# A change to a kernel

A Trainium2 kernel in Tile for eight cores. Each change is traced through the code before it is run; then its result is given, and at the end why.

## The inputs

From the reference program:

~~~python
D_MODEL = 1024
BATCH = 1
SEQ = 512
DEPTH = 1
RWKV_HEAD_DIM = 64
RWKV_HEADS = D_MODEL // (2 * RWKV_HEAD_DIM)
RWKV_WIDTH = RWKV_HEADS * RWKV_HEAD_DIM
DECAY_LORA = 64
ICLR_LORA = 64
GATE_LORA = 128
GN_EPS = 64e-5
N_DIR = 2
DA_HEAD_DIM = 64
DA_HEADS = D_MODEL // (4 * DA_HEAD_DIM)
DA_V_DIM = 2 * DA_HEAD_DIM
DA_QK_WIDTH = DA_HEADS * 2 * DA_HEAD_DIM
DA_V_WIDTH = DA_HEADS * DA_V_DIM
SUBLN_EPS = 1e-5
Q_BLOCK = 128
ROPE_THETA = 500000.0
ROPE_DIM = DA_HEAD_DIM // 4
D_FF = 4 * D_MODEL
PLE_DIM = 256
N_BRANCH = 2
RMS_EPS = 1e-6
RWKV_COLS = 3 * RWKV_WIDTH + N_DIR * DECAY_LORA + N_DIR * ICLR_LORA + GATE_LORA
DA_COLS = 2 * DA_QK_WIDTH + DA_V_WIDTH
GATE_COLS = N_BRANCH * D_MODEL
IN_COLS = RWKV_COLS + DA_COLS + GATE_COLS
kernel_name = "hybrid_rwkv7_diffattn_gated_encoder"
~~~

The reference program's inputs, by name, type and shape, before any split over the cores:

~~~text
x: bfloat16 [1, 512, 1024]
p: bfloat16 [1, 1, 512, 256]
norm_mix: bfloat16 [1, 1024]
w_in: bfloat16 [1, 1024, 5504]
shift_mu_prev: bfloat16 [1, 1920]
shift_mu_next: bfloat16 [1, 1920]
rwkv_w0: bfloat16 [1, 2, 512]
rwkv_w2: bfloat16 [1, 2, 64, 512]
rwkv_a0: bfloat16 [1, 2, 512]
rwkv_a2: bfloat16 [1, 2, 64, 512]
rwkv_g2: bfloat16 [1, 128, 512]
rwkv_k_k: bfloat16 [1, 512]
rwkv_k_a: bfloat16 [1, 512]
rwkv_r_k: bfloat16 [1, 8, 64]
rwkv_ln_w: bfloat16 [1, 512]
rwkv_ln_b: bfloat16 [1, 512]
rwkv_w_o: bfloat16 [1, 512, 1024]
da_lq1: bfloat16 [1, 64]
da_lk1: bfloat16 [1, 64]
da_lq2: bfloat16 [1, 64]
da_lk2: bfloat16 [1, 64]
da_subln_w: bfloat16 [1, 128]
da_w_o: bfloat16 [1, 512, 1024]
w_out: bfloat16 [1, 1024, 1024]
norm_ffn: bfloat16 [1, 1024]
w_ff1: bfloat16 [1, 1024, 4096]
w_ff2: bfloat16 [1, 4096, 1024]
norm_ple: bfloat16 [1, 1024]
w_ple_gate: bfloat16 [1, 1024, 1024]
w_ple_proj: bfloat16 [1, 256, 1024]
norm_final: bfloat16 [1024]
~~~

## The kernel

This version passes the check below. Parts that the changes do not touch are left out, as marked.

~~~python
import math
import numpy as np
import ml_dtypes
from concourse import mybir
import concourse.bass as bass
ALU = mybir.AluOpType
AF = mybir.ActivationFunctionType
BF = mybir.dt.bfloat16
F32 = mybir.dt.float32
ALL = ("core_a", "core_b", "hbm")
G8 = [list(range(8))]
def input_shard_spec():
# ... lines 13 to 27 left out
def _consts():
    b16 = ml_dtypes.bfloat16
    ident = np.eye(128, dtype=np.float32)
# ... lines 31 to 33 left out
    S, T = s[:, None], t[None, :]
# ... lines 35 to 39 left out
    for l in (1, 2, 4, 8, 16, 32):
        same = (S // (2 * l)) == (T // (2 * l))
        lo = same & ((S // l) % 2 == 1) & ((T // l) % 2 == 0)
        hi = same & ((S // l) % 2 == 0) & ((T // l) % 2 == 1)
        lv.append(np.where(D == 0, lo, hi))
        lvt.append(np.where(D == 0, hi, lo))
    ml = np.concatenate(lv, axis=1).astype(np.float32)
    mlt1 = lvt[0].astype(np.float32)
    eye2 = (S == T).astype(np.float32)
    blk = (d[:, None] == d[None, :]).astype(np.float32)
    rot = np.zeros((128, 128), np.float32)
# ... lines 51 to 63 left out
    one = np.ones((128, 128), np.float32)
    pieces = dict(ident=ident, m4=m4, ml=ml, mlt1=mlt1, eye2=eye2, blk=blk, rotT=rot.T, cosT=cosT, sinT=sinT, one=one)
    offs, cur, arrs = {}, 0, []
    for k, a in pieces.items():
        offs[k] = (cur, a.shape[1])
        cur += a.shape[1]
        arrs.append(a)
    big = np.concatenate(arrs, axis=1).astype(b16)
    scanm = np.ones((128, 512), np.float32)
    scanm[:64, 0::64] = 0.0
    scanm[64:, 63::64] = 0.0
    return big, offs, scanm.astype(b16)
def kernel(tc, ins, outs):
    nc = tc.nc
    PE, V, A, P, SP = nc.tensor, nc.vector, nc.scalar, nc.gpsimd, nc.sync
    ds = bass.ds
    pid = nc.partition_id()
    big, offs, scanm_np = _consts()
    big_d = nc.inline_tensor(big)
# ... lines 83 to 205 stand in the diff
            out = []
            for j, col in enumerate((c0[:, C0[nm]:C0[nm] + 1], pc[:, MUP[nm]:MUP[nm] + 1], pc[:, MUN[nm]:MUN[nm] + 1])):
                t = T(f"dg_{nm}{j}", [128, 128])
                V.tensor_scalar(t[:], (ident if base is None else base[:]), col, None, op0=ALU.mult)
                out.append(t)
            return out
# ... lines 212 to 220 stand in the diff
        V.memset(m128[:], 1.0 / 128)
        hT = T("hT", [128, 8, 512])
        ss = T("ss", [128, 4], F32)
        rs = T("rs", [128, 4], F32)
        junk = T("junk", [128, 1024])
        for tt in range(4):
# ... lines 227 to 246 stand in the diff
            return u
        def shift(u, mats, M=128, K=128, tag="r"):
            ps = PS(tag)
            for j, o in enumerate((1, 0, 2)):
                PE.matmul(ps[0:M, :], mats[j][0:K, 0:M], u[0:K, o:o + 512], start=(j == 0), stop=(j == 2))
            return ps
# ... lines 253 to 263 stand in the diff
        V.tensor_tensor_scan(I_[0:64, :], scanm[0:64, :], lw[0:64, :], 0.0, op0=ALU.mult, op1=ALU.add)
        V.tensor_tensor_scan(I_[64:128, ::-1], scanm[64:128, ::-1], lw[64:128, ::-1], 0.0, op0=ALU.mult, op1=ALU.add)
        Ex = T("Ex", [128, 512], F32)
        V.tensor_tensor(Ex[:], I_[:], lw[:], op=ALU.subtract)
# ... lines 268 to 274 stand in the diff
        V.tensor_scalar(kf[:], tha[:], hp[:, 2:3], hp[:, 3:4], op0=ALU.mult, op1=ALU.add)
        e1 = T("e1", [128, 512])
        e2 = T("e2", [128, 512])
        e3 = T("e3", [128, 512])
        A.activation(e2[:], Ex[:], AF.Exp)
        A.activation(e3[:], I_[:], AF.Exp, scale=-1.0)
        A.activation(e1[:], I_[:], AF.Exp)
        WC = T("WC", [128, 8], F32)
        A.activation(WC[0:64, :], I_[0:64, 63::64], AF.Exp)
        A.activation(WC[64:128, ::-1], I_[64:128, 0::64], AF.Exp)
# ... lines 285 to 291 stand in the diff
        gT = T("gT", [64, 512])
# ... lines 293 to 311 stand in the diff
        A.copy(rT[:], ps[:])
        u_v = padded("u_v", proj(lambda k: w_v[:, k, :], "r", 64), 64)
        ps = shift(u_v, dg["v"], 64, 64)
        vT = T("vT", [64, 512])
        A.copy(vT[:], ps[0:64, :])
        ZR = T("ZR", [128, 8, 2, 64])
        def ch(t):
            return t[:].rearrange("p (n c) -> p n c", n=8)
        V.tensor_tensor(ZR[:, :, 0, :], ch(kkn), ch(e2), op=ALU.mult)
        V.tensor_tensor(ZR[:, :, 1, :], ch(rT), ch(e1), op=ALU.mult)
        nbt = T("nbt", [128, 512])
        V.tensor_tensor(nbt[:], kkn[:], na[:], op=ALU.mult)
        V.tensor_tensor(nbt[:], nbt[:], e3[:], op=ALU.mult)
        kt = T("kt", [128, 512])
        V.tensor_tensor(kt[:], kd[:], e3[:], op=ALU.mult)
        prk = T("prk", [128, 512])
        V.tensor_tensor(prk[:], rT[:], kd[:], op=ALU.mult)
        ps = PS("r")
# ... lines 330 to 335 stand in the diff
                    yield n, d * 64, d * 64 + 64
        AM = T("AM", [128, 8, 4, 64])
        for q in range(4):
            ps = PS("r")
            pv = ps[:].rearrange("p (n c) -> p n c", n=2)
            for j in range(2):
                n = q * 2 + j
                for lo, hi in ((0, 64), (64, 128)):
                    rhs = ZR[lo:hi, n].rearrange("p a b -> p (a b)")
                    PE.matmul(pv[lo:hi, j, 0:128], nbt[lo:hi, n * 64:n * 64 + 64], rhs, start=True, stop=True)
                    PE.matmul(pv[lo:hi, j, 128:256], kt[lo:hi, n * 64:n * 64 + 64], rhs, start=True, stop=True)
            V.tensor_tensor(AM[:, q * 2:q * 2 + 2].rearrange("p n a b -> p n (a b)"), pv,
                            C["m4"].unsqueeze(1).to_broadcast([128, 2, 256]), op=ALU.mult)
        def bc(c, n=8):
            return c.unsqueeze(1).to_broadcast([128, n, 64])
        eye = C["eye2"]
        ps = PS("r")
        for n, lo, hi in each():
            PE.matmul(ps[lo:hi, n * 64:n * 64 + 64], ZR[lo:hi, n, 0, :], nbt[lo:hi, n * 64:n * 64 + 64], start=True, stop=True)
        Tm = T("Tm", [128, 8, 64])
        Um = T("Um", [128, 8, 64])
        V.tensor_tensor(Tm[:], ch(ps), bc(C["ml"][:, 0:64]), op=ALU.mult)
        V.tensor_tensor(Tm[:], Tm[:], bc(eye), op=ALU.add)
        V.tensor_tensor(Um[:], AM[:, :, 0, :], bc(C["mlt1"]), op=ALU.mult)
        V.tensor_tensor(Um[:], Um[:], bc(eye), op=ALU.add)
        def to_tok(name, src, tag="r"):
            ps = PS(tag, (128, 512), BF)
            for n, lo, hi in each():
                PE.transpose(ps[lo:hi, n * 64:n * 64 + 64], src(n, lo, hi), ident[lo:hi, lo:hi])
            t = T(name, [128, 8, 64])
            A.copy(t[:].rearrange("p n c -> p (n c)"), ps[:])
            return t
        ZV = T("ZV", [128, 8, 2, 64])
        ps = PS("r", (128, 512), BF)
        for n in range(8):
            for lo, hi in ((0, 64), (64, 128)):
                PE.transpose(ps[lo:hi, n * 64:n * 64 + 64], vT[:, n * 64:n * 64 + 64], ident[0:64, 0:64])
        Vt = T("Vt", [128, 8, 64])
        A.copy(Vt[:].rearrange("p n c -> p (n c)"), ps[:])
        ps = PS("r", (128, 512), BF)
        for n, lo, hi in each():
            PE.transpose(ps[lo:hi, n * 64:n * 64 + 64], ZR[lo:hi, n, 0, :], ident[lo:hi, lo:hi])
        A.copy(ZV[:, :, 0, :], ch(ps))
        ps = PS("r")
        for n, lo, hi in each():
            PE.matmul(ps[lo:hi, n * 64:n * 64 + 64], AM[lo:hi, n, 2, :], Vt[lo:hi, n, :], start=True, stop=True)
# ... lines 382 to 413 stand in the diff
        psq = PS("r")
        psh = PS("r")
        for n, lo, hi in each():
            PE.matmul(psg[lo:hi, n * 64:n * 64 + 64], ZU[lo:hi, n, 0, :], NBt[lo:hi, n, :], start=True, stop=True)
        GT = T("GT", [128, 8, 64])
        V.tensor_tensor(GT[:], ch(psg), bc(eye), op=ALU.add)
        for n, lo, hi in each():
            PE.matmul(psh[lo:hi, n * 64:n * 64 + 64], NBt[lo:hi, n, :], ZU[lo:hi, n, 1, :], start=True, stop=False)
            PE.matmul(psh[lo:hi, n * 64:n * 64 + 64], KTt[lo:hi, n, :], Vt[lo:hi, n, :], start=False, stop=True)
        H = T("H", [128, 8, 64])
        A.copy(H[:].rearrange("p n c -> p (n c)"), psh[:])
        for n, lo, hi in each():
            PE.matmul(psq[lo:hi, n * 64:n * 64 + 64], ZU[lo:hi, n, 0, :], AM[lo:hi, n, 1, :], start=True, stop=True)
        QT = T("QT", [128, 8, 64])
        V.tensor_tensor(QT[:], ch(psq), ZR[:, :, 1, :], op=ALU.add)
        Pst = T("Pst", [128, 8, 64])
        V.memset(Pst[0:64, 0, :], 0.0)
        V.memset(Pst[64:128, 7, :], 0.0)
        for i in range(7):
            ps = PS("r")
            for lo, hi, n in ((0, 64, i), (64, 128, 7 - i)):
                if i > 0:
# ... lines 436 to 442 stand in the diff
            PE.matmul(o, ZU[:, n, 1, :], AM[:, n, 1, :], start=True, stop=False)
            PE.matmul(o, Vt[:, n, :], AM[:, n, 3, :], start=False, stop=False)
# ... lines 445 to 467 stand in the diff
        ps = PS("o")
        PE.matmul(ps[:], C["rotT"], qk[:], start=True, stop=True)
        t1 = T("t1", [128, 512])
        t2 = T("t2", [128, 512])
        V.tensor_tensor(t1[:], qk[:], C["cosT"], op=ALU.mult)
        V.tensor_tensor(t2[:], ps[:], C["sinT"], op=ALU.mult)
        qr = T("qr", [64, 512])
        kr = T("kr", [64, 512])
        V.tensor_tensor(qr[:], t1[0:64, :], t2[0:64, :], op=ALU.add)
        V.tensor_tensor(kr[:], t1[64:128, :], t2[64:128, :], op=ALU.add)
        vd = T("vd", [128, 4, 128])
        ps = PS("o")
        for tt in range(4):
            for k in range(8):
                PE.matmul(ps[:, tt * 128:tt * 128 + 128], hT[:, k, tt * 128:tt * 128 + 128], w_dv[:, k, :],
                          start=(k == 0), stop=(k == 7))
        A.copy(vd[:].rearrange("p a b -> p (a b)"), ps[:])
        PTs = T("PTs", [128, 4, 512])
        for qt in range(4):
            ps = PS("o")
            PE.matmul(ps[:], qr[:, qt * 128:qt * 128 + 128], kr[:], start=True, stop=True)
# ... lines 489 to 495 stand in the diff
            V.tensor_scalar(pe[:], pe[:], sm[:], None, op0=ALU.mult)
            ps = PS("o", (128, 512), BF)
            for kt_ in range(4):
                PE.transpose(ps[:, kt_ * 128:kt_ * 128 + 128], pe[:, kt_ * 128:kt_ * 128 + 128], ident)
            V.tensor_copy(PTs[:, :, qt * 128:qt * 128 + 128], ps[:].rearrange("p (a b) -> p a b", a=4))
        ps = PS("o")
        for kt_ in range(4):
            PE.matmul(ps[:], vd[:, kt_, :], PTs[:, kt_, :], start=(kt_ == 0), stop=(kt_ == 3))
        oT = T("oT", [128, 512])
        A.copy(oT[:], ps[:])
        def a2a(name, src, shape):
            t = T(name, shape)
            with tc.collective(replica_groups=G8, shared_outs=[t[:]], sems=1) as cc:
                (r,) = cc.sems
                inc = cc.remote_dma_broadcast_einops(t[:], src, remote_sem=r, rearrange="R p S f -> S p R f")
                cc.wait_inc(r, inc, acquire=[t[:]])
            return t
        def ag(name, src, shape):
            t = T(name, shape)
            with tc.collective(replica_groups=G8, shared_outs=[t[:]], sems=1) as cc:
                (r,) = cc.sems
                inc = cc.remote_dma_broadcast_einops(t[:], src, remote_sem=r, repeat="R p f -> S p R f")
                cc.wait_inc(r, inc, acquire=[t[:]])
            return t
        w_pg = wload("w_pg", 1024, src=ins["w_ple_gate"][0].rearrange("(k p) f -> p k f", p=128))
        hO = T("hO", [128, 8, 64])
        V.tensor_copy(hO[:], hT[:, :, ds(pid * 64, 64)])
        gates = T("gates", [128, 16, 64])
        for hf in range(2):
            ps = PS("o")
            for m in range(8):
                for k in range(8):
# ... lines 528 to 534 stand in the diff
            PE.transpose(ps[:, k * 64:k * 64 + 64], x_own[:, k * 128:k * 128 + 128], ident[0:64, 0:64])
        xT = T("xT", [128, 512], F32)
        A.copy(xT[:], ps[:])
        ps = PS("o", (128, 128), BF)
        for k in range(2):
            PE.transpose(ps[:, k * 64:k * 64 + 64], p_own[:, k * 128:k * 128 + 128], ident[0:64, 0:64])
        pT = T("pT", [128, 128])
        A.copy(pT[:], ps[:])
        ps = PS("o")
# ... lines 544 to 547 left out
        pph = T("pph", [128, 512], F32)
        V.tensor_scalar(pph[:], ps[:], 0.5, None, op0=ALU.mult)
        lt = T("lt", [128, 2, 64], F32)
        ls = T("ls", [128, 4], F32)
        V.tensor_tensor(lt[:], lam4[:, 0::2, :], lam4[:, 1::2, :], op=ALU.mult)
        V.reduce_sum(ls[:, 0:2], lt[:], axis=mybir.AxisListType.X)
        A.activation(ls[:, 0:2], ls[:, 0:2], AF.Exp)
        V.tensor_tensor(ls[:, 2:3], ls[:, 1:2], ls[:, 0:1], op=ALU.subtract)
        V.tensor_scalar(ls[:, 3:4], ls[:, 2:3], -0.2, None, op0=ALU.add)
        w_ff = T("w_ff", [128, 8192])
        w_f1 = w_ff[:, 0:4096].rearrange("p (k f) -> p k f", k=8)
# ... lines 559 to 564 stand in the diff
        oq = T("oq", [128, 256])
        odf = od[:].rearrange("p a b -> p (a b)")
        V.tensor_tensor(oq[:], odf, odf, op=ALU.mult)
# ... lines 568 to 574 stand in the diff
        ps = PS("o")
        for m in range(8):
            for k in range(4):
                PE.matmul(ps[:, m * 64:m * 64 + 64], w_do[:, k, m * 128:m * 128 + 128], on[:, k, :], start=(k == 0), stop=(k == 3))
        mb = T("mb", [128, 512])
        V.tensor_tensor(mb[:], ps[:], gates[:, 8:16].rearrange("p m t -> p (m t)"), op=ALU.mult)
        yR = a2a("yR", yo[:].rearrange("p (s f) -> p s f", s=8), [64, 8, 64])
# ... lines 582 to 584 left out
        ps = PS("r")
        for m in range(8):
            for k in range(4):
                PE.matmul(ps[:, m * 64:m * 64 + 64], w_ro[:, k, m * 128:m * 128 + 128], yP[:, k, :], start=(k == 0), stop=(k == 3))
        mg = T("mg", [128, 512])
        V.tensor_tensor(mg[:], ps[:], gates[:, 0:8].rearrange("p m t -> p (m t)"), op=ALU.mult)
        V.tensor_tensor(mg[:], mg[:], mb[:], op=ALU.add)
        def small_mm(w, rhs):
            ps = PS("r")
            for m in range(8):
                for k in range(8):
# ... lines 596 to 620 stand in the diff
            ps = PS("r")
            for k in range(8):
                PE.matmul(ps[:].rearrange("p (r t) -> p r t", r=8), w_f1[:, k, m * 128:m * 128 + 128], hAv[:, :, k, :],
# ... lines 624 to 657 stand in the diff
~~~

## The check

Each version is built for the chip and then run in the instruction-level simulator with its race detector on. The run must end, and the outputs must be finite and agree with the reference within bounds. A version can fail by a data race, a semaphore race, a deadlock, NaN or inf, wrong values, a read of memory that it has not written, or a refusal by the build. The simulator fills memory that was never written with NaN and refuses most reads of bytes that still belong to an earlier tile. Tile gives a tile its slot at its first write; tiles of one tag take their slots in the order in which the code first writes them, while other ready work may be reordered; a deadlock over slots is found when the kernel is built.

## Change 1, to the kernel above

~~~diff
--- before.py
+++ after.py
@@ -83,123 +83,149 @@
     scanm_d = nc.inline_tensor(scanm_np)
     CE = math.exp(-0.5)
     with tc.sbuf_pool(name="sb", bufs=1) as sb, tc.psum_pool(name="ps", bufs=1) as pp:
-        TAGS = {"x_sb": ("s0", 1), "hA": ("s0", 1), "fR": ("s0", 1), "hT": ("s1", 1), "f2": ("s1", 1),
-                "w_gt": ("s2", 1), "w_ff": ("s2", 1), "w_rw": ("s6", 1), "w_pg": ("s6", 1), "w_out": ("s7", 1), "fin": ("s7", 1),
-                "f1": ("s4", 1), "AM": ("s4", 1), "PTs": ("s5", 1), "oo": ("s5", 1)}
-        for tag, n, names in (
-            ("xn", 2, "xn0 xn1 xn2 xn3"), ("tf", 5, "thw lw Ex ssk lnv n1_xg n2_xg n3_xg tg x3"),
-            ("X", 2, "X1 X2 X3 X4 X5"), ("Tm", 2, "Tm Tm1 Tm2 Tm3 Tm4"), ("Um", 2, "Um Um1 Um2 Um3 Um4 Um5"),
-            ("u", 3, "u_wd u_ad u_gd u_k u_r u_v"), ("pe", 2, "pe0 pe1 pe2 pe3"), ("nsq", 1, "n1_sq n2_sq n3_sq"),
-            ("nh", 2, "n1_h n2_h n3_h"),
-            ("tb", 11, "twd tha na kf sgd sqk rkk kd e1 e2 e3 kkn rT prk t1 t2 qk yb dv dq rv oq lno"),
-        ):
-            for nm in names.split():
-                TAGS[nm] = (tag, n)
-        def T(name, shape, dt=BF):
-            if name in TAGS:
-                return sb.tile(shape, dt, name=name, tag=TAGS[name][0], bufs=TAGS[name][1])
-            return sb.tile(shape, dt, name=name)
+        TAGS = {"x_sb": "s0", "hA": "s0", "fR": "s0", "hT": "s1", "f2": "s1", "w_gt": "s2", "w_ff": "s2",
+                "w_rw": "s6", "w_pg": "s6", "w_out": "s7", "fin": "s7", "fR1": "s0",
+                "thw": "b0", "lnv": "b0", "x1": "b0",
+                "lw": "b1", "x2": "b1",
+                "I_": "b2", "x3": "b2",
+                "Ex": "b3", "tg": "b3",
+                "junk": "b4", "oo": "b4",
+                "twd": "d0", "x1g": "d0",
+                "tha": "d1", "n1_sq": "d1",
+                "na": "d2", "x2g": "d2",
+                "kf": "d3", "n2_sq": "d3",
+                "sqk": "d4", "sq3": "d4",
+                "dgk": "d5", "x3g": "d5",
+                "kT": "d6", "mg": "d6",
+                "warm": "d7", "mb": "d7",
+                "prk": "d8", "dq": "d8",
+                "e1": "d9", "yb": "d9",
+                "e2": "d10", "rv": "d10",
+                "e3": "d11", "yo": "d11",
+                "AM": "f0", "f1": "f0",
+                "PTs": "f1_", "fR0": "f1_",
+                "t1": "t1", "lno": "t1",
+                "t2": "t2", "oR": "t2",}
+        ROT = {"Xr": 4, "Tmr": 4, "Umr": 4, "pe": 2, "xn": 2, "u": 4}
+        def T(name, shape, dt=BF, rot=None):
+            if rot:
+                return sb.tile(shape, dt, name=name, tag=rot, bufs=ROT[rot])
+            return sb.tile(shape, dt, name=name, tag=TAGS.get(name, name))
         def PS(tag, shape=(128, 512), dt=F32):
             return pp.tile(list(shape), dt, name="ps_" + tag, tag=tag, bufs={"r": 5, "o": 3}[tag])
+        def nosync(after, before):
+            tc.add_manual_dep(after.ins, before.ins.name,
+                              mybir.DependencyInfo(mybir.DependencyClass.NoSync, mybir.DependencyReason.DATA), reason="order")
+        tanhs = []
+        def ld(dst, src, eng=SP):
+            return eng.dma_start(out=dst, in_=src)
+        warm = T("warm", [128, 512])
+        V.memset(warm[:], 0.0)
+        psw = PS("o")
+        for i in range(12):
+            PE.matmul(psw[:], warm[:, 0:128], warm[:], start=True, stop=True)
         x_sb = T("x_sb", [128, 4, 1024])
         xv = ins["x"][0].rearrange("(t p) f -> p t f", p=128)
-        for tt in range(4):
-            SP.dma_start(out=x_sb[:, tt, :], in_=xv[:, tt, :])
         cst = T("cst", [128, big.shape[1]])
-        A.dma_start(out=cst[:], in_=big_d[:, :])
-        C = {k: cst[:, o:o + n] for k, (o, n) in offs.items()}
-        ident = C["ident"]
-        prow = T("prow", [64, 128])
-        V.memset(prow[:], 0.0)
-        def rows(r, n, src, c0=0, c1=128):
-            A.dma_start(out=prow[r:r + n, c0:c1], in_=src)
-        rows(0, 8, ins["norm_mix"][0].rearrange("(a b) -> a b", b=128))
+        pa = T("pa", [40, 128])
+        pb = T("pb", [16, 64])
+        w_rw = T("w_rw", [128, 8, 960])
+        w_lora, w_gd, w_v = w_rw[:, :, 0:256], w_rw[:, :, 256:384], w_rw[:, :, 384:448]
+        w_k, w_r, w_qk, w_dv = w_rw[:, :, 448:576], w_rw[:, :, 576:704], w_rw[:, :, 704:832], w_rw[:, :, 832:960]
+        wv = ins["w_in"][0].rearrange("(k p) f -> p k f", p=128)
         mup, mun = ins["shift_mu_prev"], ins["shift_mu_next"]
-        rows(32, 3, mup[0, 1536:1920].rearrange("(a b) -> a b", b=128))
-        rows(35, 3, mun[0, 1536:1920].rearrange("(a b) -> a b", b=128))
-        for dup in (0, 64):
-            rows(38, 3, mup[0, 0:1536].rearrange("(a b) -> a b", b=512)[:, ds(pid * 64, 64)], dup, dup + 64)
-            rows(41, 3, mun[0, 0:1536].rearrange("(a b) -> a b", b=512)[:, ds(pid * 64, 64)], dup, dup + 64)
-            rows(46, 1, ins["rwkv_k_k"][0:1, :], dup, dup + 64)
-            rows(47, 1, ins["rwkv_k_a"][0:1, :], dup, dup + 64)
-            rows(48, 1, ins["rwkv_r_k"][0, 0:1, :], dup, dup + 64)
-            rows(49, 1, ins["rwkv_ln_w"][0:1, :], dup, dup + 64)
-            rows(50, 1, ins["rwkv_ln_b"][0:1, :], dup, dup + 64)
-            rows(44, 1, ins["rwkv_w0"][0, dup // 64:dup // 64 + 1, :], dup, dup + 64)
-            rows(45, 1, ins["rwkv_a0"][0, dup // 64:dup // 64 + 1, :], dup, dup + 64)
-        rows(51, 1, ins["da_subln_w"][0:1, :])
-        rows(8, 8, ins["norm_ffn"][0].rearrange("(a b) -> a b", b=128))
-        rows(16, 8, ins["norm_ple"][0].rearrange("(a b) -> a b", b=128))
-        rows(24, 8, ins["norm_final"].rearrange("(a b) -> a b", b=128))
-        wv = ins["w_in"][0].rearrange("(k p) f -> p k f", p=128)
-        def wload(name, cols, k=8, eng=SP, src=None):
-            t = T(name, [128, k, cols])
-            eng.dma_start(out=t[:], in_=src)
-            return t
-        w_rw = T("w_rw", [128, 8, 1024])
-        w_lora, w_gd, w_v = w_rw[:, :, 0:256], w_rw[:, :, 256:384], w_rw[:, :, 384:448]
-        w_k, w_r, w_qk, w_dv = (w_rw[:, :, o:o + 128] for o in (448, 576, 704, 832))
-        def ld(dst, src):
-            SP.dma_start(out=dst, in_=src)
-        ld(w_lora, wv[:, :, 1536:1792])
-        for dup in (0, 64):
-            ld(w_k[:, :, dup:dup + 64], wv[:, :, ds(pid * 64 + 512, 64)])
-        ld(w_v, wv[:, :, ds(pid * 64 + 1024, 64)])
-        for dup in (0, 64):
-            ld(w_r[:, :, dup:dup + 64], wv[:, :, ds(pid * 64, 64)])
-        ld(w_gd, wv[:, :, 1792:1920])
+        ld(x_sb[:, 0, :], xv[:, 0, :])
+        ld(cst[:, 0:128], big_d[:, 0:128], A)
+        ld(pa[0:8, :], ins["norm_mix"][0].rearrange("(a b) -> a b", b=128), A)
+        ld(x_sb[:, 1, :], xv[:, 1, :])
+        ld(x_sb[:, 2, :], xv[:, 2, :])
+        ld(x_sb[:, 3, :], xv[:, 3, :])
+        ld(pa[8:11, :], mup[0, 1536:1920].rearrange("(a b) -> a b", b=128), P)
+        ld(pa[11:14, :], mun[0, 1536:1920].rearrange("(a b) -> a b", b=128), P)
+        ld(pb[0:3, :], mup[0, 0:1536].rearrange("(a b) -> a b", b=512)[:, ds(pid * 64, 64)], P)
+        ld(pb[3:6, :], mun[0, 0:1536].rearrange("(a b) -> a b", b=512)[:, ds(pid * 64, 64)], P)
+        ld(pb[6:8, :], ins["rwkv_w0"][0], P)
+        ld(pb[8:10, :], ins["rwkv_a0"][0], P)
         w2b = T("w2b", [128, 128])
         a2b = T("a2b", [128, 128])
         V.memset(w2b[:], 0.0)
         V.memset(a2b[:], 0.0)
+        ld(w_lora, wv[:, :, 1536:1792])
         for d in range(2):
             o = d * 64
-            P.dma_start(out=w2b[o:o + 64, o:o + 64], in_=ins["rwkv_w2"][0, d])
-            P.dma_start(out=a2b[o:o + 64, o:o + 64], in_=ins["rwkv_a2"][0, d])
+            ld(w2b[o:o + 64, o:o + 64], ins["rwkv_w2"][0, d], P)
+            ld(a2b[o:o + 64, o:o + 64], ins["rwkv_a2"][0, d], P)
+        for dup in (0, 64):
+            ld(w_k[:, :, dup:dup + 64], wv[:, :, ds(pid * 64 + 512, 64)])
+        for i, nme in enumerate(("rwkv_k_k", "rwkv_k_a", "rwkv_ln_w", "rwkv_ln_b")):
+            ld(pb[10 + i:11 + i, :], ins[nme][0:1, :], P)
+        ld(pb[14:15, :], ins["rwkv_r_k"][0, 0:1, :], P)
+        ld(pa[14:15, :], ins["da_subln_w"][0:1, :], P)
+        scanm = T("scanm", [128, 512])
+        ld(scanm[:], scanm_d[:, :])
+        for dup in (0, 64):
+            ld(w_r[:, :, dup:dup + 64], wv[:, :, ds(pid * 64, 64)])
+        ld(w_v, wv[:, :, ds(pid * 64 + 1024, 64)])
+        ld(cst[:, 128:], big_d[:, 128:])
+        ld(w_gd, wv[:, :, 1792:1920])
         g2 = T("g2", [128, 64])
-        P.dma_start(out=g2[:], in_=ins["rwkv_g2"][0])
-        scanm = T("scanm", [128, 512])
-        P.dma_start(out=scanm[:], in_=scanm_d[:, :])
-        lam4 = T("lam4", [128, 4, 64])
-        for i, nme in enumerate(("da_lq1", "da_lk1", "da_lq2", "da_lk2")):
-            P.dma_start(out=lam4[:, i, :], in_=ins[nme][0:1, :].to_broadcast([128, 64]))
+        ld(g2[:], ins["rwkv_g2"][0], P)
         head = pid // 2
-        comp = pid % 2
         ld(w_qk[:, :, 0:64], wv[:, :, ds(pid * 64 + 1920, 64)])
         ld(w_qk[:, :, 64:128], wv[:, :, ds(pid * 64 + 2432, 64)])
         ld(w_dv, wv[:, :, ds(head * 128 + 2944, 128)])
+        for i, nme in enumerate(("norm_ffn", "norm_ple")):
+            ld(pa[15 + 8 * i:23 + 8 * i, :], ins[nme][0].rearrange("(a b) -> a b", b=128), P)
+        ld(pa[31:39, :], ins["norm_final"].rearrange("(a b) -> a b", b=128), P)
+        lam4 = T("lam4", [128, 4, 64])
+        for i, nme in enumerate(("da_lq1", "da_lk1", "da_lq2", "da_lk2")):
+            ld(lam4[:, i, :], ins[nme][0:1, :].to_broadcast([128, 64]), P)
         x_own = T("x_own", [64, 1024])
-        SP.dma_start(out=x_own[:], in_=ins["x"][0, ds(pid * 64, 64), :])
+        ld(x_own[:], ins["x"][0, ds(pid * 64, 64), :])
         p_own = T("p_own", [64, 256])
-        SP.dma_start(out=p_own[:], in_=ins["p"][0, 0])
+        ld(p_own[:], ins["p"][0, 0])
         w_gt = T("w_gt", [128, 8, 2048])
         for q in range(4):
-            SP.dma_start(out=w_gt[:, :, q * 512:(q + 1) * 512], in_=wv[:, :, 3456 + q * 512:3456 + (q + 1) * 512])
+            ld(w_gt[:, :, q * 512:(q + 1) * 512], wv[:, :, 3456 + q * 512:3456 + (q + 1) * 512])
+        def wload(name, cols, k=8, src=None):
+            t = T(name, [128, k, cols])
+            ld(t[:], src)
+            return t
         w_pp = wload("w_pp", 1024, 2, src=ins["w_ple_proj"][0].rearrange("(k p) f -> p k f", p=128))
         w_do = wload("w_do", 1024, 4, src=ins["da_w_o"][0].rearrange("(k p) f -> p k f", p=128))
         w_ro = wload("w_ro", 1024, 4, src=ins["rwkv_w_o"][0].rearrange("(k p) f -> p k f", p=128))
         w_out = wload("w_out", 1024, src=ins["w_out"][0].rearrange("(k p) f -> p k f", p=128))
-        ps = PS("o", (128, 64), BF)
-        PE.transpose(ps[:, 0:64], prow[:], ident[0:64, 0:64])
-        pc = T("pc", [128, 64], F32)
-        V.tensor_copy(pc[:], ps[:, 0:64])
-        MUP = {"wd": 32, "ad": 33, "gd": 34, "r": 38, "k": 39, "v": 40}
-        MUN = {"wd": 35, "ad": 36, "gd": 37, "r": 41, "k": 42, "v": 43}
+        C = {k: cst[:, o:o + n] for k, (o, n) in offs.items()}
+        ident = C["ident"]
+        ps = PS("o", (128, 8), BF)
+        PE.transpose(ps[:], pa[0:8, :], ident[0:8, 0:8])
+        gmix = T("gmix", [128, 8], F32)
+        V.tensor_copy(gmix[:], ps[:])
+        ps = PS("o", (128, 56), BF)
+        PE.transpose(ps[:, 0:40], pa[0:40, :], ident[0:40, 0:40])
+        PE.transpose(ps[0:64, 40:56], pb[:], ident[0:16, 0:16])
+        PE.transpose(ps[64:128, 40:56], pb[:], ident[0:16, 0:16])
+        pc = T("pc", [128, 56], F32)
+        V.tensor_copy(pc[:], ps[:])
+        MUP = {"wd": 8, "ad": 9, "gd": 10, "r": 40, "k": 41, "v": 42}
+        MUN = {"wd": 11, "ad": 12, "gd": 13, "r": 43, "k": 44, "v": 45}
+        KK, KA, LNW, LNB, RK, SUB, GF, GP, GO = 50, 51, 52, 53, 54, 14, 15, 23, 31
         c0 = T("c0", [128, 12], F32)
-        V.tensor_tensor(c0[:, 0:3], pc[:, 32:35], pc[:, 35:38], op=ALU.add)
-        V.tensor_tensor(c0[:, 3:6], pc[:, 38:41], pc[:, 41:44], op=ALU.add)
+        V.tensor_tensor(c0[:, 0:3], pc[:, 8:11], pc[:, 11:14], op=ALU.add)
+        V.tensor_tensor(c0[:, 3:6], pc[:, 40:43], pc[:, 43:46], op=ALU.add)
         V.tensor_scalar(c0[:, 0:6], c0[:, 0:6], -1.0, 1.0, op0=ALU.mult, op1=ALU.add)
         C0 = {"wd": 0, "ad": 1, "gd": 2, "r": 3, "k": 4, "v": 5}
         hp = T("hp", [128, 8], F32)
-        V.tensor_scalar(hp[:, 0:2], pc[:, 44:46], 0.5, None, op0=ALU.mult)
-        V.tensor_scalar(hp[:, 2:3], pc[:, 47:48], 0.5, None, op0=ALU.mult)
-        V.tensor_scalar(hp[:, 3:4], pc[:, 47:48], -0.5, 1.0, op0=ALU.mult, op1=ALU.add)
-        V.tensor_scalar(hp[:, 4:5], pc[:, 51:52], 0.8, None, op0=ALU.mult)
-        V.memset(hp[:, 5:6], 10.0 * math.log(2.0))
-        V.memset(hp[:, 6:7], 64e-5)
-        V.memset(hp[:, 7:8], 1e-6)
-        eps2 = T("eps2", [128, 1], F32)
-        V.memset(eps2[:], 1e-5)
+        for j, base in ((0, 46), (1, 48)):
+            V.tensor_scalar(hp[0:64, j:j + 1], pc[0:64, base:base + 1], 0.5, None, op0=ALU.mult)
+            V.tensor_scalar(hp[64:128, j:j + 1], pc[64:128, base + 1:base + 2], 0.5, None, op0=ALU.mult)
+        V.tensor_scalar(hp[:, 2:3], pc[:, KA:KA + 1], 0.5, None, op0=ALU.mult)
+        V.tensor_scalar(hp[:, 3:4], pc[:, KA:KA + 1], -0.5, 1.0, op0=ALU.mult, op1=ALU.add)
+        V.tensor_scalar(hp[:, 4:5], pc[:, SUB:SUB + 1], 0.8, None, op0=ALU.mult)
+        epsc = T("epsc", [128, 4], F32)
+        V.memset(epsc[:, 0:1], 64e-5)
+        V.memset(epsc[:, 1:2], 1e-6)
+        V.memset(epsc[:, 2:3], 1e-5)
         nhalf = T("nhalf", [128, 4], F32)
         V.memset(nhalf[:], -0.5)
         def diag3(nm, base=None):
@@ -212,9 +238,11 @@
         dg = {nm: diag3(nm) for nm in ("wd", "k", "r", "v", "gd")}
         dg["ad"] = diag3("ad", a2b)
         rkw = T("rkw", [128, 64])
-        V.tensor_scalar(rkw[:], C["one"][:, 0:64], pc[:, 48:49], None, op0=ALU.mult)
+        V.tensor_scalar(rkw[:], C["one"][:, 0:64], pc[:, RK:RK + 1], None, op0=ALU.mult)
         m64 = T("m64", [64, 64])
         V.memset(m64[:], 1.0 / 64)
+        cen = T("cen", [64, 64])
+        V.tensor_tensor(cen[:], ident[0:64, 0:64], m64[:], op=ALU.subtract)
         m1024 = T("m1024", [128, 128])
         V.memset(m1024[:], 1.0 / 1024)
         m128 = T("m128", [128, 128])
@@ -227,20 +255,20 @@
             A.activation(junk[:], x_sb[:, tt, :], AF.Square, accum_out=ss[:, tt:tt + 1])
             V.tensor_scalar(ss[:, tt:tt + 1], ss[:, tt:tt + 1], 1.0 / 1024, 1e-6, op0=ALU.mult, op1=ALU.add)
             P.tensor_tensor(rs[:, tt:tt + 1], ss[:, tt:tt + 1], nhalf[:, 0:1], op=ALU.pow)
-            xn = T(f"xn{tt}", [128, 1024])
+            xn = T(f"xn{tt}", [128, 1024], rot="xn")
             V.tensor_scalar(xn[:], x_sb[:, tt, :], rs[:, tt:tt + 1], None, op0=ALU.mult)
             ps = PS("r", (128, 1024), BF)
             for k in range(8):
                 PE.transpose(ps[:, k * 128:(k + 1) * 128], xn[:, k * 128:(k + 1) * 128], ident)
             V.tensor_tensor(hT[:, :, tt * 128:(tt + 1) * 128], ps[:].rearrange("p (k f) -> p k f", k=8),
-                            pc[:, 0:8].unsqueeze(2).to_broadcast([128, 8, 128]), op=ALU.mult)
+                            gmix[:].unsqueeze(2).to_broadcast([128, 8, 128]), op=ALU.mult)
         def proj(w, tag, M=128):
             ps = PS(tag)
             for k in range(8):
                 PE.matmul(ps[0:M, :], w(k), hT[:, k, :], start=(k == 0), stop=(k == 7))
             return ps
         def padded(name, ps, M=128):
-            u = T(name, [128, 514])
+            u = T(name, [128, 514], rot="u")
             V.memset(u[0:M, 0:1], 0.0)
             V.memset(u[0:M, 513:514], 0.0)
             A.copy(u[0:M, 1:513], ps[0:M, :])
@@ -253,11 +281,11 @@
         u_wd = padded("u_wd", proj(lambda k: w_lora[:, k, 0:128], "r"))
         ps = shift(u_wd, dg["wd"])
         twd = T("twd", [128, 512])
-        A.activation(twd[:], ps[:], AF.Tanh)
+        tanhs.append(A.activation(twd[:], ps[:], AF.Tanh))
         ps = PS("r")
         PE.matmul(ps[:], w2b[:], twd[:], start=True, stop=True)
         thw = T("thw", [128, 512], F32)
-        A.activation(thw[:], ps[:], AF.Tanh, scale=0.5, bias=hp[:, 0:1])
+        tanhs.append(A.activation(thw[:], ps[:], AF.Tanh, scale=0.5, bias=hp[:, 0:1]))
         lw = T("lw", [128, 512], F32)
         V.tensor_scalar(lw[:], thw[:], -0.5 * CE, -0.5 * CE, op0=ALU.mult, op1=ALU.add)
         I_ = T("I_", [128, 512], F32)
@@ -268,7 +296,7 @@
         u_ad = padded("u_ad", proj(lambda k: w_lora[:, k, 128:256], "r"))
         ps = shift(u_ad, dg["ad"])
         tha = T("tha", [128, 512])
-        A.activation(tha[:], ps[:], AF.Tanh, scale=0.5, bias=hp[:, 1:2])
+        tanhs.append(A.activation(tha[:], ps[:], AF.Tanh, scale=0.5, bias=hp[:, 1:2]))
         na = T("na", [128, 512])
         V.tensor_scalar(na[:], tha[:], -0.5, -0.5, op0=ALU.mult, op1=ALU.add)
         kf = T("kf", [128, 512])
@@ -285,7 +313,7 @@
         u_gd = padded("u_gd", proj(lambda k: w_gd[:, k, :], "o"))
         ps = shift(u_gd, dg["gd"], tag="o")
         sgd = T("sgd", [128, 512])
-        A.activation(sgd[:], ps[:], AF.Tanh, scale=0.5)
+        tanhs.append(A.activation(sgd[:], ps[:], AF.Tanh, scale=0.5))
         V.tensor_scalar(sgd[:], sgd[:], 0.5, 0.5, op0=ALU.mult, op1=ALU.add)
         ps = PS("o")
         PE.matmul(ps[0:64, :], g2[:], sgd[:], start=True, stop=True)
@@ -293,19 +321,25 @@
         A.copy(gT[:], ps[0:64, :])
         u_k = padded("u_k", proj(lambda k: w_k[:, k, :], "r"))
         ps_k = shift(u_k, dg["k"])
-        sqk = T("sqk", [128, 512])
-        A.activation(sqk[:], ps_k[:], AF.Square, scale=pc[:, 46:47])
+        kT = T("kT", [128, 512])
+        A.copy(kT[:], ps_k[:])
+        sqk = T("sqk", [64, 512])
+        A.activation(sqk[:], ps_k[0:64, :], AF.Square, scale=pc[0:64, KK:KK + 1])
+        ps = PS("r", (128, 4))
+        for t4 in range(4):
+            PE.matmul(ps[:, t4:t4 + 1], sqk[:, t4 * 128:t4 * 128 + 128], C["one"][0:64, 0:1], start=True, stop=True)
+        rk4 = T("rk4", [128, 4], F32)
+        V.tensor_scalar(rk4[:], ps[:], 1e-24, None, op0=ALU.max)
+        P.tensor_tensor(rk4[:], rk4[:], nhalf[:], op=ALU.pow)
+        dgk = T("dgk", [128, 4, 128])
+        for t4 in range(4):
+            V.tensor_scalar(dgk[:, t4, :], ident, rk4[:, t4:t4 + 1], None, op0=ALU.mult)
         ps = PS("r")
-        PE.matmul(ps[:], C["blk"], sqk[:], start=True, stop=True)
-        ssk = T("ssk", [128, 512], F32)
-        V.tensor_scalar(ssk[:], ps[:], 1e-24, None, op0=ALU.max)
-        A.activation(ssk[:], ssk[:], AF.Ln, scale=float(2.0 ** 20))
-        rkk = T("rkk", [128, 512])
-        A.activation(rkk[:], ssk[:], AF.Exp, scale=-0.5, bias=hp[:, 5:6])
+        PE.matmul(ps[:], C["one"], dgk[:].rearrange("p a b -> p (a b)"), start=True, stop=True)
         kkn = T("kkn", [128, 512])
-        V.scalar_tensor_tensor(kkn[:], ps_k[:], pc[:, 46:47], rkk[:], op0=ALU.mult, op1=ALU.mult)
+        V.scalar_tensor_tensor(kkn[:], kT[:], pc[:, KK:KK + 1], ps[:], op0=ALU.mult, op1=ALU.mult)
         kd = T("kd", [128, 512])
-        V.tensor_tensor(kd[:], ps_k[:], kf[:], op=ALU.mult)
+        V.tensor_tensor(kd[:], kT[:], kf[:], op=ALU.mult)
         u_r = padded("u_r", proj(lambda k: w_r[:, k, :], "r"))
         ps = shift(u_r, dg["r"])
         rT = T("rT", [128, 512])
@@ -330,6 +364,10 @@
         PE.matmul(ps[0:64, :], rkw[:], prk[:], start=True, stop=True)
         bon = T("bon", [64, 512])
         V.tensor_tensor(bon[:], ps[0:64, :], vT[:], op=ALU.mult)
+        gnA = T("gnA", [64, 512])
+        V.tensor_scalar(gnA[:], gT[:], pc[0:64, LNW:LNW + 1], None, op0=ALU.mult)
+        gnB = T("gnB", [64, 512])
+        V.scalar_tensor_tensor(gnB[:], bon[:], pc[0:64, LNB:LNB + 1], gT[:], op0=ALU.add, op1=ALU.mult)
         def each():
             for n in range(8):
                 for d in range(2):
@@ -382,32 +420,42 @@
         A.copy(ZV[:, :, 1, :], ch(ps))
         NBt = to_tok("NBt", lambda n, lo, hi: nbt[lo:hi, n * 64:n * 64 + 64])
         KTt = to_tok("KTt", lambda n, lo, hi: kt[lo:hi, n * 64:n * 64 + 64])
+        Th, Uh = [Tm[:, 0:4, :], Tm[:, 4:8, :]], [Um[:, 0:4, :], Um[:, 4:8, :]]
+        def quads(h):
+            for j in range(4):
+                for lo, hi in ((0, 64), (64, 128)):
+                    yield j, h * 4 + j, lo, hi, slice(j * 64, j * 64 + 64)
+        def c4(ap):
+            return ap.rearrange("p (n c) -> p n c", n=4)
         for li in range(1, 6):
-            X = T(f"X{li}", [128, 8, 64])
-            ps = PS("r")
-            for n, lo, hi in each():
-                PE.matmul(ps[lo:hi, n * 64:n * 64 + 64], AM[lo:hi, n, 0, :], Tm[lo:hi, n, :], start=True, stop=True)
-            V.tensor_tensor(X[:], ch(ps), bc(C["ml"][:, li * 64:li * 64 + 64]), op=ALU.mult)
-            psu = PS("r")
-            for n, lo, hi in each():
-                PE.matmul(psu[lo:hi, n * 64:n * 64 + 64], X[lo:hi, n, :], Um[lo:hi, n, :], start=True, stop=True)
-            if li < 5:
-                pst = PS("r")
-                for n, lo, hi in each():
-                    PE.matmul(pst[lo:hi, n * 64:n * 64 + 64], Um[lo:hi, n, :], X[lo:hi, n, :], start=True, stop=True)
-                Tn = T(f"Tm{li}", [128, 8, 64])
-                V.tensor_tensor(Tn[:], ch(pst), Tm[:], op=ALU.add)
-                Tm = Tn
-            Un = T(f"Um{li}", [128, 8, 64])
-            V.tensor_tensor(Un[:], ch(psu), Um[:], op=ALU.add)
-            Um = Un
+            for h in range(2):
+                Tc, Uc = Th[h], Uh[h]
+                X = T(f"X{li}_{h}", [128, 4, 64], rot="Xr")
+                ps = PS("r", (128, 256))
+                for j, n, lo, hi, cs in quads(h):
+                    PE.matmul(ps[lo:hi, cs], AM[lo:hi, n, 0, :], Tc[lo:hi, j, :], start=True, stop=True)
+                V.tensor_tensor(X[:], c4(ps[:]), bc(C["ml"][:, li * 64:li * 64 + 64], 4), op=ALU.mult)
+                psu = PS("r", (128, 256))
+                for j, n, lo, hi, cs in quads(h):
+                    PE.matmul(psu[lo:hi, cs], ident[lo:hi, lo:hi], Uc[lo:hi, j, :], start=True, stop=False)
+                    PE.matmul(psu[lo:hi, cs], X[lo:hi, j, :], Uc[lo:hi, j, :], start=False, stop=True)
+                if li < 5:
+                    pst = PS("r", (128, 256))
+                    for j, n, lo, hi, cs in quads(h):
+                        PE.matmul(pst[lo:hi, cs], Uc[lo:hi, j, :], X[lo:hi, j, :], start=True, stop=True)
+                    Tn = T(f"Tm{li}_{h}", [128, 4, 64], rot="Tmr")
+                    V.tensor_tensor(Tn[:], c4(pst[:]), Tc, op=ALU.add)
+                    Th[h] = Tn[:]
+                Un = T(f"Um{li}_{h}", [128, 4, 64], rot="Umr")
+                A.copy(Un[:], c4(psu[:]))
+                Uh[h] = Un[:]
         ZU = T("ZU", [128, 8, 2, 64])
         for q in range(2):
             ps = PS("r")
             for j in range(4):
                 n = q * 4 + j
                 for lo, hi in ((0, 64), (64, 128)):
-                    PE.matmul(ps[lo:hi, j * 128:j * 128 + 128], Um[lo:hi, n, :],
+                    PE.matmul(ps[lo:hi, j * 128:j * 128 + 128], Uh[q][lo:hi, j, :],
                               ZV[lo:hi, n].rearrange("p a b -> p (a b)"), start=True, stop=True)
             A.copy(ZU[:, q * 4:q * 4 + 4].rearrange("p n a b -> p (n a b)"), ps[:])
         psg = PS("r")
@@ -436,7 +484,7 @@
                     PE.matmul(ps[lo:hi, 0:64], GT[lo:hi, n, :], Pst[lo:hi, n, :], start=True, stop=False)
                 PE.matmul(ps[lo:hi, 0:64], ident[lo:hi, lo:hi], H[lo:hi, n, :], start=(i == 0), stop=True)
             V.tensor_scalar(Pst[0:64, i + 1, :], ps[0:64, 0:64], WC[0:64, i:i + 1], None, op0=ALU.mult)
-            A.activation(Pst[64:128, 6 - i, :], ps[64:128, 0:64], AF.Copy, scale=WC[64:128, i:i + 1])
+            V.tensor_scalar(Pst[64:128, 6 - i, :], ps[64:128, 0:64], WC[64:128, i:i + 1], None, op0=ALU.mult)
         psy = PS("r")
         for n in range(8):
             o = psy[0:64, n * 64:n * 64 + 64]
@@ -445,23 +493,20 @@
             PE.matmul(o, Pst[:, n, :], QT[:, n, :], start=False, stop=True)
         yb = T("yb", [64, 512])
         A.copy(yb[:], psy[0:64, :])
-        ps = PS("r")
-        PE.matmul(ps[0:64, :], m64[:], yb[:], start=True, stop=True)
-        dv = T("dv", [64, 512])
-        V.tensor_tensor(dv[:], yb[:], ps[0:64, :], op=ALU.subtract)
+        psd = PS("r")
+        PE.matmul(psd[0:64, :], cen[:], yb[:], start=True, stop=True)
         dq = T("dq", [64, 512])
-        V.tensor_tensor(dq[:], dv[:], dv[:], op=ALU.mult)
+        A.activation(dq[:], psd[0:64, :], AF.Square)
         ps = PS("r")
         PE.matmul(ps[0:64, :], m64[:], dq[:], start=True, stop=True)
         lnv = T("lnv", [64, 512], F32)
-        A.activation(lnv[:], ps[0:64, :], AF.Ln, bias=hp[0:64, 6:7])
+        gn_ln = A.activation(lnv[:], ps[0:64, :], AF.Ln, bias=epsc[0:64, 0:1])
         rv = T("rv", [64, 512])
         A.activation(rv[:], lnv[:], AF.Exp, scale=-0.5)
-        V.tensor_tensor(dv[:], dv[:], rv[:], op=ALU.mult)
-        V.tensor_scalar(dv[:], dv[:], pc[0:64, 49:50], pc[0:64, 50:51], op0=ALU.mult, op1=ALU.add)
-        V.tensor_tensor(dv[:], dv[:], bon[:], op=ALU.add)
         yo = T("yo", [64, 512])
-        V.tensor_tensor(yo[:], dv[:], gT[:], op=ALU.mult)
+        V.tensor_tensor(yo[:], psd[0:64, :], rv[:], op=ALU.mult)
+        V.tensor_tensor(yo[:], yo[:], gnA[:], op=ALU.mult)
+        V.tensor_tensor(yo[:], yo[:], gnB[:], op=ALU.add)
         ps = proj(lambda k: w_qk[:, k, :], "o")
         qk = T("qk", [128, 512])
         A.copy(qk[:], ps[:])
@@ -489,7 +534,7 @@
             mx = T(f"mx{qt}", [128, 1], F32)
             V.reduce_max(mx[:], ps[:], axis=mybir.AxisListType.X)
             V.tensor_scalar(mx[:], mx[:], -0.125, None, op0=ALU.mult)
-            pe = T(f"pe{qt}", [128, 512])
+            pe = T(f"pe{qt}", [128, 512], rot="pe")
             sm = T(f"sm{qt}", [128, 1], F32)
             A.activation(pe[:], ps[:], AF.Exp, scale=0.125, bias=mx[:], accum_out=sm[:])
             V.reciprocal(sm[:], sm[:])
@@ -528,7 +573,7 @@
                     c = (hf * 8 + m) * 128
                     PE.matmul(ps[:, m * 64:m * 64 + 64], w_gt[:, k, c:c + 128], hO[:, k, :], start=(k == 0), stop=(k == 7))
             gv = gates[:, hf * 8:hf * 8 + 8].rearrange("p m t -> p (m t)")
-            A.activation(gv, ps[:], AF.Tanh, scale=0.5)
+            tanhs.append(A.activation(gv, ps[:], AF.Tanh, scale=0.5))
             V.tensor_scalar(gv, gv, 0.5, 0.5, op0=ALU.mult, op1=ALU.add)
         ps = PS("o", (128, 512), BF)
         for k in range(8):
@@ -559,6 +604,10 @@
         w_f2 = w_ff[:, 4096:8192].rearrange("p (k f) -> p k f", k=4)
         ld(w_f1, ins["w_ff1"][0].rearrange("(k p) f -> p k f", p=128))
         ld(w_f2, ins["w_ff2"][0].rearrange("(k p) f -> p k f", p=128))
+        pre = A.preload_act_table_set("natural_log_exp_and_others")
+        for t_ in tanhs:
+            nosync(pre, t_)
+        nosync(gn_ln, pre)
         oR = a2a("oR", oT[:].rearrange("p (s f) -> p s f", s=8), [128, 8, 64])
         od = T("od", [128, 4, 64])
         V.scalar_tensor_tensor(od[:], oR[:, 1::2, :], ls[:, 3:4], oR[:, 0::2, :], op0=ALU.mult, op1=ALU.add)
@@ -568,7 +617,7 @@
         ps = PS("o")
         PE.matmul(ps[:, 0:256], m128[:], oq[:], start=True, stop=True)
         lno = T("lno", [128, 256], F32)
-        A.activation(lno[:], ps[:, 0:256], AF.Ln, bias=eps2[:])
+        nosync(A.activation(lno[:], ps[:, 0:256], AF.Ln, bias=epsc[:, 2:3]), pre)
         A.activation(lno[:], lno[:], AF.Exp, scale=-0.5)
         on = T("on", [128, 4, 64])
         V.scalar_tensor_tensor(on[:].rearrange("p a b -> p (a b)"), odf, hp[:, 4:5], lno[:], op0=ALU.mult, op1=ALU.mult)
@@ -596,25 +645,27 @@
                     PE.matmul(ps[:, m * 64:m * 64 + 64], w[:, k, m * 128:m * 128 + 128], rhs[:, k * 64:k * 64 + 64],
                               start=(k == 0), stop=(k == 7))
             return ps
-        def rms(name, xf, gcol, odt=BF):
+        def meansq(name, xf):
             sq = T(name + "_sq", [128, 512])
             A.activation(sq[:], xf[:], AF.Square)
-            ps = PS("r")
+            ps = PS("o", (128, 64))
             for k in range(8):
-                PE.matmul(ps[:, 0:64], m1024[:], sq[:, k * 64:k * 64 + 64], start=(k == 0), stop=(k == 7))
-            ln = T(name + "_ln", [128, 64], F32)
-            A.activation(ln[:], ps[:, 0:64], AF.Ln, bias=hp[:, 7:8])
-            A.activation(ln[:], ln[:], AF.Exp, scale=-0.5)
-            xg = T(name + "_xg", [128, 512], F32)
-            V.tensor_tensor(ch(xg), ch(xf), pc[:, gcol:gcol + 8].unsqueeze(2).to_broadcast([128, 8, 64]), op=ALU.mult)
-            h = T(name + "_h", [128, 512], odt)
-            V.tensor_tensor(ch(h), ch(xg), ln[:].unsqueeze(1).to_broadcast([128, 8, 64]), op=ALU.mult)
-            return h
+                PE.matmul(ps[:], m1024[:], sq[:, k * 64:k * 64 + 64], start=(k == 0), stop=(k == 7))
+            return ps
+        def gcol(c):
+            return pc[:, c:c + 8].unsqueeze(2).to_broadcast([128, 8, 64])
+        def bt(t):
+            return t[:].unsqueeze(1).to_broadcast([128, 8, 64])
         ps = small_mm(w_out, mg)
         x1 = T("x1", [128, 512], F32)
         V.tensor_tensor(x1[:], ps[:], xT[:], op=ALU.add)
-        h1 = rms("n1", x1, 8)
-        hA = ag("hA", h1[:], [128, 8, 512])
+        x1g = T("x1g", [128, 512])
+        V.tensor_tensor(ch(x1g), ch(x1), gcol(GF), op=ALU.mult)
+        hA = ag("hA", x1g[:], [128, 8, 512])
+        ps = meansq("n1", x1)
+        r2 = T("r2", [128, 64], F32)
+        V.tensor_scalar(r2[:], ps[:], 1e-6, None, op0=ALU.add)
+        V.reciprocal(r2[:], r2[:])
         hAv = hA[:].rearrange("p r (k t) -> p r k t", k=8)
         f1 = T("f1", [128, 4, 512])
         for m in range(4):
@@ -624,34 +675,61 @@
                           start=(k == 0), stop=(k == 7))
             A.activation(f1[:, m, :], ps[:], AF.Relu)
             V.tensor_tensor(f1[:, m, :], f1[:, m, :], f1[:, m, :], op=ALU.mult)
-        f2 = T("f2", [128, 8, 8, 64])
-        for m in range(8):
-            ps = PS("r")
-            for k in range(4):
-                PE.matmul(ps[:], w_f2[:, k, m * 128:m * 128 + 128], f1[:, k, :], start=(k == 0), stop=(k == 3))
-            if m % 2:
-                A.copy(f2[:, :, m, :], ch(ps))
-            else:
-                V.tensor_copy(f2[:, :, m, :], ch(ps))
-        fR = a2a("fR", f2[:].rearrange("p s m t -> p s (m t)"), [128, 8, 512])
-        ps = PS("r")
-        for r in range(8):
-            PE.matmul(ps[:], ident, fR[:, r, :], start=(r == 0), stop=(r == 7))
+        f2 = T("f2", [128, 2, 8, 4, 64])
         x2 = T("x2", [128, 512], F32)
-        V.tensor_tensor(x2[:], ps[:], x1[:], op=ALU.add)
-        h2 = rms("n2", x2, 16)
-        ps = small_mm(w_pg, h2)
+        fRs = []
+        for hf in range(2):
+            for m in range(4):
+                ps = PS("r")
+                for k in range(4):
+                    c = (hf * 4 + m) * 128
+                    PE.matmul(ps[:], w_f2[:, k, c:c + 128], f1[:, k, :], start=(k == 0), stop=(k == 3))
+                if m % 2:
+                    A.copy(f2[:, hf, :, m, :], ch(ps))
+                else:
+                    V.tensor_copy(f2[:, hf, :, m, :], ch(ps))
+            fR = T(f"fR{hf}", [128, 8, 256])
+            with tc.collective(replica_groups=G8, shared_outs=[fR[:]], sems=1) as cc:
+                (r,) = cc.sems
+                inc = cc.remote_dma_broadcast_einops(fR[:], f2[:, hf].rearrange("p s m t -> p s (m t)"), remote_sem=r,
+                                                     rearrange="R p S f -> S p R f")
+                cc.wait_inc(r, inc, acquire=[fR[:]])
+            ps = PS("r", (128, 256))
+            for r in range(8):
+                PE.matmul(ps[:], ident, fR[:, r, :], start=(r == 0), stop=(r == 7))
+            hs = slice(hf * 256, hf * 256 + 256)
+            V.tensor_tensor(x2[:, hs].rearrange("p (m t) -> p m t", m=4), ps[:].rearrange("p (m t) -> p m t", m=4),
+                            r2[:].unsqueeze(1).to_broadcast([128, 4, 64]), op=ALU.mult)
+            V.tensor_tensor(x2[:, hs], x2[:, hs], x1[:, hs], op=ALU.add)
+        x2g = T("x2g", [128, 512])
+        V.tensor_tensor(ch(x2g), ch(x2), gcol(GP), op=ALU.mult)
+        ps2 = meansq("n2", x2)
+        lr = T("lr", [128, 64], F32)
+        A.activation(lr[:], ps2[:], AF.Ln, bias=epsc[:, 1:2])
+        A.activation(lr[:], lr[:], AF.Exp, scale=-0.5)
+        V.tensor_tensor(x2[:], x2[:], pph[:], op=ALU.add)
+        ps = small_mm(w_pg, x2g)
         tg = T("tg", [128, 512], F32)
-        A.activation(tg[:], ps[:], AF.Tanh, scale=0.5)
+        V.tensor_tensor(ch(tg), ch(ps), bt(lr), op=ALU.mult)
+        A.activation(tg[:], tg[:], AF.Tanh, scale=0.5)
         x3 = T("x3", [128, 512], F32)
-        V.tensor_tensor(x2[:], x2[:], pph[:], op=ALU.add)
         V.tensor_tensor(x3[:], tg[:], pph[:], op=ALU.mult)
         V.tensor_tensor(x3[:], x3[:], x2[:], op=ALU.add)
-        ho = rms("n3", x3, 24)
+        sq3 = T("sq3", [128, 512])
+        A.activation(sq3[:], x3[:], AF.Square)
+        ps3 = PS("o", (64, 4))
+        for k in range(8):
+            PE.matmul(ps3[:, 0:1], sq3[:, k * 64:k * 64 + 64], m1024[:, 0:1], start=(k == 0), stop=(k == 7))
+        r3 = T("r3", [64, 1], F32)
+        V.tensor_scalar(r3[:], ps3[:, 0:1], 1e-6, None, op0=ALU.add)
+        P.tensor_tensor(r3[:], r3[:], nhalf[0:64, 0:1], op=ALU.pow)
+        x3g = T("x3g", [128, 512])
+        V.tensor_tensor(ch(x3g), ch(x3), gcol(GO), op=ALU.mult)
         ps = PS("r", (64, 1024), BF)
         for k in range(8):
-            PE.transpose(ps[:, k * 128:k * 128 + 128], ho[:, k * 64:k * 64 + 64], ident)
+            PE.transpose(ps[:, k * 128:k * 128 + 128], x3g[:, k * 64:k * 64 + 64], ident)
         oo = T("oo", [64, 1024])
-        A.copy(oo[:], ps[:])
+        A.activation(oo[:, 0:512], ps[:, 0:512], AF.Copy, scale=r3[:])
+        V.tensor_scalar(oo[:, 512:1024], ps[:, 512:1024], r3[:], None, op0=ALU.mult)
         fin = ag("fin", oo[:], [64, 8, 1024])
         SP.dma_start(out=outs[0][0].rearrange("(r t) f -> t r f", r=8), in_=fin[:])
~~~

### Trace

1. The hunks, in order.
   - Setup: new `TAGS`/`ROT` map, a warm-up on `warm`/`psw`, `prow [64,128]` replaced by `pa [40,128]` and `pb [16,64]`, loads reordered, `w_rw` 1024→960 columns, `pc` 64→56 columns, new `gmix` and `epsc`, `hp` columns 5–7 dropped.
   - Constants: `cen` added, `rkw` column index moved.
   - Norm and `padded`: `gmix` replaces `pc[:, 0:8]`; rotation tags `xn` and `u`.
   - Tanhs collected. Key norm rebuilt through `rk4`/`dgk`. `gnA` and `gnB` added.
   - Inverse: split in halves, with `Xr`, `Tmr`, `Umr` of four slots; `psu` accumulates through `ident`.
   - State scan on VectorE; group norm through `cen`/`psd`.
   - Act-table preload with ordering edges.
   - FFN: `x1g` gathered unscaled, `r2` applied later, `fR0`/`fR1` in halves.
   - Tail: `lr`, `r3`, `x3g`, `oo` in two halves.

2. Writers of `pa`, which replaces a tile that had `V.memset(prow[:], 0.0)`. Its loads are `pa[0:8]`, `pa[8:11]`, `pa[11:14]`, `pa[14:15]`, then `pa[15 + 8 * i:23 + 8 * i]` for i=0,1, giving 15:23 and 23:31, and finally `pa[31:39]`. The union is rows 0–38. The tile has 40 rows. Does anything write row 39? The hunk from `pa = T("pa", [40, 128])` to the transposes is printed whole. It holds no memset of `pa`, and no other line writes it. Row 39 stays unwritten.

3. Writers of `pb`: rows 0:3, 3:6, 6:8, 8:10; `pb[10 + i:11 + i]` for i=0..3 gives 10, 11, 12, 13; `pb[14:15]`. The union is 0–14 of 16. Row 15 is unwritten too.

4. Are those rows read? `PE.transpose(ps[:, 0:40], pa[0:40, :], ident[0:40, 0:40])` names all 40 partitions of `pa`, row 39 included. `PE.transpose(ps[0:64, 40:56], pb[:], ident[0:16, 0:16])` and its twin at 64:128 name all 16 rows of `pb`. Tags `pa` and `pb` belong to one tile each, so no earlier tile supplies those bytes. Three instructions therefore read memory never written, on every schedule.

5. Could this be harmless because no consumer uses columns 39 and 55? `GO = 31` with eight columns ends at 38, and `RK = 54` is the last `pb` column, so nothing uses those two by name. But `V.tensor_copy(pc[:], ps[:])` reads them. The Trainium skill (TensorE page) describes a PE transpose as a matmul with identity, `out = in.T @ identity`. As arithmetic, out[m, n] sums `pa[k, m] * ident[k, n]` over k = 0..39, and the term k=39 is NaN·0, or NaN·1 at n = 39, so NaN for every n. A datapath that merely moves elements would confine NaN to columns 39 and 55. Either way the unwritten bytes are read. The first transpose, `pa[0:8, :]`, reads only written rows, so `gmix` is sound.

6. Other `pc` indices: `mup` rows 8–10 and `mun` 11–13 match `MUP`/`MUN` for wd, ad, gd; `pb` rows 0–5 land at 40–45. `w0` goes to 46 and 47, with `pc[64:128, base + 1:base + 2]` picking direction 1; `a0` to 48 and 49. `KK..RK` = 50..54 match load order. These close.

7. Key norm. `sqk [64,512]` against `one[0:64, 0:1]` gives per-token sums in `ps[:, t4:t4+1]`. `rk4` is copied to SBUF by VectorE before the GpSimd `pow`, so GpSimd meets no PSUM. `one.T @ dgk` broadcasts it to all partitions. `kkn` has one PSUM tensor input, `ps`, and `kT` in SBUF. Closed.

8. Inverse, li=1, h=0: four `j` by two `lo`. Does the second pair's `start=True` break the first in the same bank? Each `ident` matmul and its `start=False` partner are adjacent, and the pair is finished before the next `start` in that quadrant. The Trainium skill (PSUM page) says only has_written bits are cleared, not data, so finished sums stay. `ident.T @ U + X.T @ U` replaces the old add. Slots: li=1 writes `Tmr` 0,1, li=2 writes 2,3, li=3 reuses 0,1, whose readers are in li=2 and the adds of li=2. `Umr` writes ten tiles the same way. At li=5 no `Tm` is written. `Uh[q][lo:hi, j, :]` has n = q*4+j. Closed.

9. Shared single-slot tags: `thw`→`lnv`→`x1`, `Ex`→`tg`, `warm`→`mb`, `AM`→`f1`, `PTs`→`fR0`, `x_sb`→`hA`→`fR1`. In each the earlier tile's last reader precedes the next first write; for `hA`, the last `f1` matmul precedes the `fR1` write. No cycle shows.

10. Preload edges: `nosync(pre, t_)` for every tanh in the list, `nosync(gn_ln, pre)`, and the same for the `AF.Ln` activation into `lno`. Do the gate tanhs need anything after `gn_ln`? They use `hO`, `w_gt` and the `o` ring; `psd` and the group norm use `r`. The attention path between uses only `o`. No cycle.

11. Space, bytes per partition. s0,s1,s2,s6,s7: 8192+8192+32768+16384+16384 = 81920. b, d, f, t tags: 10240+12288+8192+2048 = 32768, total 114688. Constants and small inputs 9728, total 124416; `w_pp`,`w_do`,`w_ro` 20480, total 144896. Diagonals 4608, `u` 4224, `xn` 4096, total 157824. Remaining work tiles about 50944, narrow tiles about 2272: near 211040, with `yP` (left out) taken as 512. The Trainium skill gives about 208 KiB usable, 212992. It fits narrowly.

12. FFN and tail. relu² scales by the square of the norm factor, and `r2` = 1/(ms+1e-6) is per own token, as are the columns of `fR`. `x2[:, hs]` takes m=0..3 then 4..7. `ps3[:, 0:1]` is [64,1] per token, matching `oo`'s partitions. `meansq("n2")` reads `x2` before the in-place `pph` add, in code order. Closed.

13. Weighing. The one fault, certain on every schedule, is the read of `pa` row 39 and `pb` row 15, after the zeroing of the parameter tile was dropped and the tiles stayed one row larger than their loads. It comes early, at the `pc` transposes, before any collective. If the read itself is not reported, NaN in `pc` would follow; survival would need a pure element-moving transpose and no objection to columns 39 and 55. The forecast is a failure as a read of unwritten memory.

Verdict before the run: it reads memory that it has not written, or goes out of bounds (chance of passing: 14 in 100).

### Result

The version produced NaN or inf.

~~~text
concourse.bass_interp.WorkerFailure: Worker process crashed during simulation: 1 (exit code 1), 2 (exit code 1), 3 (exit code 1), 4 (exit code 1), 5 (exit code 1), 6 (exit code 1), 7 (exit code 1), 8 (exit code 1)
Worker 1 raised bass_rust.NonfiniteError: ps_o_199 has 256 nan elements, 3.571428571428571%
(The other workers' errors are in this exception's `raised`, and on stderr.)
~~~

## Trying a fix

Steps 2 to 5 found this fault. `ps_o_199` has 256/0.035714 = 7168 = 128·56 elements, the tile copied into `pc`; its 256 NaN are two full columns, 39 and 55. The repair gives `pa` row 39 and `pb` row 15 finite values.

~~~diff
--- before.py
+++ after.py
@@ -130,4 +130,6 @@
         pa = T("pa", [40, 128])
         pb = T("pb", [16, 64])
+        V.memset(pa[:], 0.0)
+        V.memset(pb[:], 0.0)
         w_rw = T("w_rw", [128, 8, 960])
         w_lora, w_gd, w_v = w_rw[:, :, 0:256], w_rw[:, :, 256:384], w_rw[:, :, 384:448]
~~~

Both whole tiles are zeroed before their loads, so every row that the transposes name is written, and columns 39 and 55 become zero. Tile orders each load after the memset that it overlaps. The memsets start at partition 0 and add no space. The remaining risk is a later fault hidden by this early stop, such as the accuracy of the rebuilt norms. A pass is more likely than not. Chance of passing: 80 in 100.

The patched version passed the check.

The run confirms that zeroing both tiles before their loads cures the fault and that no second fault stood behind it in the simulator; the patched version was not run on a chip. The change stays whole. It adds an ordering: each load of `pa` and `pb` now waits for the memset of its tile. The other place to mend is the ranges: name only rows 0 to 38 and 0 to 14, and copy only filled columns.

## Why change 1 failed

The simulator fills unwritten memory with NaN, by the check's rule, and a transpose reads every partition that its operand names, whether or not its output column is used later. The passing kernel was protected by `V.memset(prow[:], 0.0)`, which zeroed its spare rows 52 to 63.

In the simulator the count shows the stray rows reaching only columns 39 and 55, which no printed line uses after the copy into `pc`. No chip was run. If a chip's transpose keeps the stray values in those columns too, they do no harm there, and the memsets change no result that is used.

The trace in hindsight. Steps 2 to 4 decided it, and their row counts hold. Step 13 and the verdict forecast a refused read of unwritten memory, where the run reported NaN instead. Step 5 left open "NaN for every n" against NaN confined to two columns; the run settles it as confined, since each bad row gives one column of 128. Step 13's fallback, "NaN in `pc` would follow", came one tile later than the report, which names the PSUM tile. Step 11 assumed one size, `yP` taken as 512; the run shows only that the build accepted the kernel. The patched version leaves the key norm, split inverse and FFN halves of steps 7, 8 and 12 alone, and it passed with them. The trace named no second fault, and the passing run showed none.

To carry over. When a change replaces a zeroed staging tile by smaller ones without a memset, add up the rows that the loads write and compare them with the rows that each transpose names, even where the extra output columns are never used.
